# A change to a kernel

A Trainium2 kernel in Tile. Each change is traced through the code before it is run; then its result is given, and at the end why.

## The inputs

From the reference program:

~~~python
D_MODEL = 2048
BATCH = 1
SEQ = 256
DEPTH = 1
GRID_W = 64
CTX_LEN = 256
MLA_HEADS = 8
Q_LORA = 512
KV_LORA = 256
NOPE_DIM = 128
ROPE_DIM = 64
V_DIM = 128
QK_DIM = NOPE_DIM + ROPE_DIM
ROPE_THETA = 10000.0
Q_BLOCK = 128
CHUNK = 128
SGU_GROUPS = 8
SGU_WIDTH = 1024
SGU_GROUP_DIM = SGU_WIDTH // SGU_GROUPS
D_FF = ((8 * D_MODEL // 3 + 255) // 256) * 256
N_BRANCH = 2
N_MOD = 6
EPS = 1e-6
OFF_KVC = Q_LORA
OFF_U = OFF_KVC + KV_LORA + ROPE_DIM
OFF_V = OFF_U + SGU_WIDTH
OFF_GATE = OFF_V + SGU_WIDTH
IN_COLS = OFF_GATE + N_BRANCH * D_MODEL
kernel_name = "hybrid_mla_sgu_prefix_dit_block"
_first_inputs = setup_inputs
_narrow_inputs = setup_inputs
~~~

The reference program's inputs, by name, type and shape:

~~~text
x: float32 [1, 256, 2048]
c: float32 [1, 2048]
ctx: float32 [1, 256, 2048]
c_ctx: float32 [2048]
w_mod: float32 [1, 2048, 12288]
b_mod: float32 [1, 12288]
norm1_g: float32 [1, 2048]
w_in: float32 [1, 2048, 6976]
q_norm_g: float32 [1, 512]
kv_norm_g: float32 [1, 256]
w_uq: float32 [1, 512, 1536]
w_ukv: float32 [1, 256, 2048]
qk_norm_q: float32 [1, 192]
qk_norm_k: float32 [1, 192]
sgu_norm_g: float32 [1, 1024]
sgu_norm_b: float32 [1, 1024]
w_spatial: float32 [1, 8, 128, 128]
b_spatial: float32 [1, 8, 128]
w_br_attn: float32 [1, 1024, 2048]
w_br_sgu: float32 [1, 1024, 2048]
w_out: float32 [1, 2048, 2048]
norm2_g: float32 [1, 2048]
w_ffn_in: float32 [1, 2048, 11264]
w_ffn_out: float32 [1, 5632, 2048]
~~~

## The kernel

This version passes the check below.

~~~python
from contextlib import ExitStack
import numpy as np
import concourse.bass as bass
import concourse.tile as tile
from concourse import mybir
from concourse._compat import with_exitstack
F32 = mybir.dt.float32
F32R = mybir.dt.float32r
AF = mybir.ActivationFunctionType
ALU = mybir.AluOpType
P = 128
D = 2048
KT = D // P
SEQ = 256
CTX = 256
TOK = SEQ + CTX
GRID_W = 64
HEADS = 8
Q_LORA = 512
KV_LORA = 256
NOPE = 128
ROPE = 64
V_DIM = 128
QK_DIM = NOPE + ROPE
CHUNK = 128
GROUPS = 8
SGU_W = 1024
D_FF = 5632
FT = D_FF // P
EPS = 1e-6
OFF_KVC = Q_LORA
OFF_U = OFF_KVC + KV_LORA + ROPE
OFF_V = OFF_U + SGU_W
OFF_GATE = OFF_V + SGU_W
WCOLS = 2048
WHALF = 1024
WPART = 512
RAW_BUFS = 10
MOD2_NOW = ((2, 1), (3, 0), (3, 1))
MOD2_DUE = 7
PM_BUFS = 4
W_BUFS = 8
GATE_RATE = 2.2
ATT_RATE = 2.9
SGU_RATE = 0.0
MOD_RATE = 1.4
KGROUPS = [list(range(a, b)) for a, b in ((0, 2), (2, 4), (4, 6), (6, 8), (8, 12), (12, 16))]
KV_ENDS = [6, 8, 12, 16]
MOD1 = [[0], [1], [2, 3], [4, 5], [6, 7], [8, 9], [10, 11], [12, 13], [14, 15]]
ORDER = "MMCMCCCMCCCCCXMKCMCKCMCKMCCCMCCKCCACCCC"
X2_AT = 8
HOLD_AT = 0
NT_KV, NT_Q, NT_V, NT_U, NT_G = 3, 4, 8, 8, 32
NT_GE = 4
NT_IN = NT_Q + NT_V + NT_U + NT_GE
ATT_GATES = [2, 2, 2, 2, 0, 4, 0, 2]
UQ_GATES = [2, 2, 0, 0, 0, 0]
SGU_GATES = [4, 4]
RW_BMOD, RW_N2, RW_SG, RW_SB, RW_BSP = 0, 16, 20, 22, 24
PR_BMOD = 0
PR_N1 = 96
PR_N2 = PR_N1 + KT
PR_QN = PR_N2 + KT
PR_KVN = PR_QN + 4
PR_GQ = PR_KVN + 2
PR_GK = PR_GQ + 2
PR_END = PR_GK + 2
C_HALF = 2 * P + 2 * SEQ
C_ROW = C_HALF + 2
C_SEL = C_ROW + 4
C_QUAD = C_SEL + 2
CST_END = C_QUAD + P
def in_chunks():
    out = []
    for g, ks in enumerate(KGROUPS):
        c = max(1, (WCOLS // P) // len(ks))
        out += [(g, list(range(i, min(i + c, NT_IN)))) for i in range(0, NT_IN, c)]
    return out
def kv_groups():
    return [list(range(a, b)) for a, b in zip([0] + KV_ENDS, KV_ENDS)]
@with_exitstack
def block_kernel(
    ctx: ExitStack,
    tc: tile.TileContext,
    xT: bass.AP,
    cxT: bass.AP,
    cT: bass.AP,
    prm_d: bass.AP,
    cst_d: bass.AP,
    wmod1: bass.AP,
    wmod2: bass.AP,
    win: bass.AP,
    wkv: bass.AP,
    wgate: bass.AP,
    wuq: bass.AP,
    wuk: bass.AP,
    wuv: bass.AP,
    wsp: bass.AP,
    rows: bass.AP,
    xN: bass.AP,
    wbrs: bass.AP,
    wbra: bass.AP,
    wout: bass.AP,
    wffi: bass.AP,
    wffo: bass.AP,
    out: bass.AP,
):
    nc = tc.nc
    V = nc.vector
    S = nc.scalar
    cp = ctx.enter_context(tc.tile_pool(name="cp", bufs=1))
    wp = ctx.enter_context(tc.tile_pool(name="wp", bufs=W_BUFS))
    gp = ctx.enter_context(tc.tile_pool(name="gp", bufs=60))
    sp = ctx.enter_context(tc.tile_pool(name="sp", bufs=8))
    dp = ctx.enter_context(tc.tile_pool(name="dp", bufs=1, space=bass.MemoryType.DRAM))
    pm = ctx.enter_context(tc.tile_pool(name="pm", bufs=PM_BUFS, space=bass.MemoryType.PSUM))
    pa = ctx.enter_context(tc.tile_pool(name="pa", bufs=8 - PM_BUFS, space=bass.MemoryType.PSUM))
    cnt = [0]
    def uid():
        cnt[0] += 1
        return cnt[0]
    def slot(dt=F32):
        return gp.tile([P, 512], dt, tag="g", name=f"g{uid()}")
    def small(cols, name, bufs=8):
        return sp.tile([P, cols], F32, tag=name, name=f"{name}{uid()}", bufs=bufs)
    def mmbank():
        return pm.tile([P, 512], F32, tag="mm", name=f"mm{uid()}")
    def auxbank():
        return pa.tile([P, 512], F32, tag="aux", name=f"ax{uid()}")
    prm = cp.tile([P, PR_END], F32, name="prm")
    c_sb = cp.tile([P, KT, 2], F32, name="c_sb")
    cst = cp.tile([P, CST_END], F32, name="cst")
    nc.sync.dma_start(c_sb, cT)
    ones = cp.tile([P, P], F32, name="ones")
    V.memset(ones, 1.0)
    ident = cst[:, 0:P]
    perm = cst[:, P:2 * P]
    rcos = cst[:, 2 * P:2 * P + SEQ]
    rsin = cst[:, 2 * P + SEQ:2 * P + 2 * SEQ]
    quad = cst[:, C_QUAD:C_QUAD + P]
    sel2 = cst[:, C_SEL:C_SEL + 2]
    def load_act(src):
        out = []
        for p in range(KT // 2):
            t = slot()
            nc.sync.dma_start(t.rearrange("p (k t) -> p k t", k=2), src[p])
            out.append(t)
        return out
    xs = load_act(xT)
    nc.sync.dma_start(prm, prm_d)
    nc.sync.dma_start(cst, cst_d)
    def pcol(i):
        return prm[:, i:i + 1]
    silw = cp.tile([P, KT * 2 + 32], F32, name="silw")
    V.memset(silw[:, KT * 2:], 0.0)
    sil = silw[:, 0:KT * 2].rearrange("p (k a) -> p k a", a=2)
    S.activation(sil, c_sb, AF.Silu)
    point5 = cp.tile([P, 32], F32, name="point5")
    V.memset(point5, 0.5)
    unit = cp.tile([P, 64], F32, name="unit")
    V.memset(unit, 0.0)
    V.memset(unit[:, 32:33], 1.0)
    b1p = cp.tile([P, KT], F32, name="b1p")
    V.tensor_scalar_add(b1p, prm[:, PR_BMOD + KT:PR_BMOD + 2 * KT], 1.0)
    eps = cp.tile([P, 1], F32, name="eps")
    V.memset(eps, EPS)
    class W:
        def __init__(self, src, ncols, split=True):
            self.raw = []
            self.parts = []
            for s in range(0, ncols, WHALF):
                n = min(WHALF, ncols - s)
                raw = wp.tile([P, WHALF], F32, tag="raw", name=f"raw{uid()}", bufs=RAW_BUFS)
                nc.sync.dma_start(raw[:, :n], src[P * s:P * (s + n)].rearrange("(p f) -> p f", p=P))
                self.raw.append(raw)
                if split:
                    for q in range(0, n, WPART):
                        e = min(WPART, n - q)
                        hi = wp.tile([P, WPART], F32R, tag="whi", name=f"whi{uid()}")
                        lo = wp.tile([P, WPART], F32R, tag="wlo", name=f"wlo{uid()}")
                        S.activation(hi[:, :e], raw[:, q:q + e], AF.Copy)
                        V.tensor_tensor(out=lo[:, :e], in0=raw[:, q:q + e], in1=hi[:, :e].bitcast(F32),
                                        op=ALU.subtract)
                        self.parts.append((hi, lo))
        def cols(self, c0, n=P):
            hi, lo = self.parts[c0 // WPART]
            c0 %= WPART
            return hi[:, c0:c0 + n], lo[:, c0:c0 + n]
    def flat(ap, off, ncols):
        return ap[off:off + P * ncols]
    def mm(out, lhsT, rhs, start=True, stop=True):
        nc.tensor.matmul(out, lhsT, rhs, start=start, stop=stop)
    def mm3(out, a, b, start, stop):
        mm(out, a[0], b[0], start, False)
        mm(out, a[0], b[1], False, False)
        mm(out, a[1], b[0], False, stop)
    def mm_wide(ps, a, act, start, stop):
        if not stop:
            mm(ps, a[0], act, start, False)
            mm(ps[:, 0:256], a[1], act[:, 0:256], False, False)
        else:
            mm(ps[:, 0:256], a[1], act[:, 0:256], start, False)
            mm(ps, a[0], act, False, True)
    def mm_wides(pss, parts, act, start, stop):
        def whole():
            for ps, a in zip(pss, parts):
                mm(ps, a[0], act, start, stop)
        def first():
            for ps, a in zip(pss, parts):
                mm(ps[:, 0:256], a[1], act[:, 0:256], start and stop, False)
        for step in (first, whole) if stop else (whole, first):
            step()
    def row_bcast(i):
        t = slot()
        nc.sync.dma_start(t, rows[i:i + 1, :].to_broadcast([P, 512]))
        return t
    def split_to(dst_hi, dst_lo, src):
        S.activation(dst_hi, src, AF.Copy)
        V.tensor_tensor(out=dst_lo, in0=src, in1=dst_hi.bitcast(F32), op=ALU.subtract)
    def hilo(t):
        return t[:, 0:256], t[:, 256:512]
    def rsqrt(dst, var, n):
        pp = dst.shape[0]
        a = slot()[:pp, :n]
        b = slot()[:pp, :n]
        S.activation(a, var, AF.Sqrt)
        V.reciprocal(a, a)
        V.tensor_tensor(out=b, in0=var, in1=a, op=ALU.mult)
        V.scalar_tensor_tensor(out=b, in0=b, scalar=-0.5, in1=a, op0=ALU.mult, op1=ALU.mult)
        V.scalar_tensor_tensor(out=dst, in0=b, scalar=1.5, in1=a, op0=ALU.add, op1=ALU.mult)
    def rms_rstd(dst, ps, dim, n):
        v = slot()[:dst.shape[0], :n]
        V.tensor_scalar(out=v, in0=ps, scalar1=1.0 / dim, scalar2=EPS, op0=ALU.mult, op1=ALU.add)
        rsqrt(dst, v, n)
    rst = cp.tile([P, TOK], F32, name="rst")
    ssum = auxbank()
    def quads(ps, i, n, lhsT, rhs):
        q = 32 * (i % 4)
        mm(ps[q:q + 32], lhsT, rhs, i < 4, i >= n - 4)
    def stats(tiles, off):
        part = auxbank()
        for p in range(KT // 2):
            sq = slot()
            S.activation(sq, tiles[p], AF.Square)
            for k in range(2):
                quads(part[:, 0:256], 2 * p + k, KT, ones[:, 0:32], sq[:, k * 256:(k + 1) * 256])
        e = slot()
        S.activation(e[:, 0:256], part[:, 0:256], AF.Copy)
        mm(ssum[:, off:off + 256], quad, e[:, 0:256])
        rms_rstd(rst[:, off:off + 256], ssum[:, off:off + 256], D, 256)
    stats(xs, 0)
    hs = {}
    hc = {}
    late = []
    mod1_off = [0]
    def mod1_item(ks):
        n = len(ks)
        ps = auxbank()
        for s in range(2):
            w = W(flat(wmod1, mod1_off[0], KT * n * P), KT * n * P, split=False)
            mod1_off[0] += P * KT * n * P
            per = WHALF // (n * P)
            for k in range(KT):
                quads(ps[:, s * n * P:(s + 1) * n * P], k, KT, silw[:, 2 * k:2 * k + 32],
                      w.raw[k // per][:, k % per * n * P:(k % per + 1) * n * P])
        e = slot()
        S.activation(e[:, :2 * n * P], ps[:, :2 * n * P], AF.Copy)
        mp = auxbank()
        for i in range(2 * n):
            nc.tensor.transpose(mp[:, i * P:(i + 1) * P], e[:, i * P:(i + 1) * P], ident)
        m = small(8, "m1")
        V.tensor_reduce(out=m[:, 0:4 * n].rearrange("p (i s) -> p i s", s=2),
                        in_=mp[:, 0:2 * n * P].rearrange("p (i q s) -> p i s q", i=2 * n, q=4)[:, :, 0:2, :],
                        op=ALU.add, axis=mybir.AxisListType.X)
        def per_ch(c, i):
            return c[:, i + ks[0]:i + ks[0] + n].unsqueeze(2).to_broadcast([P, n, 2])
        def parts(t, i):
            return t[:, 2 * n * i:2 * n * (i + 1)].rearrange("p (j s) -> p j s", j=n)
        sh, sc = parts(m, 0), parts(m, 1)
        V.tensor_tensor(out=sh, in0=sh, in1=per_ch(prm, PR_BMOD), op=ALU.add)
        V.tensor_tensor(out=sc, in0=sc, in1=per_ch(b1p, 0), op=ALU.add)
        V.tensor_tensor(out=sc, in0=sc, in1=per_ch(prm, PR_N1), op=ALU.mult)
        def apply(tiles, store, s):
            hh = slot()[:, :n * 256]
            V.tensor_tensor(out=hh.rearrange("p (k t) -> p k t", k=n),
                            in0=tiles[ks[0] // 2][:, ks[0] % 2 * 256:ks[0] % 2 * 256 + n * 256].rearrange(
                                "p (k t) -> p k t", k=n),
                            in1=rst[:, s * 256:(s + 1) * 256].unsqueeze(1).to_broadcast([P, n, 256]),
                            op=ALU.mult)
            for jj, k in enumerate(ks):
                v = hh[:, jj * 256:(jj + 1) * 256]
                S.activation(v, v, AF.Identity, bias=m[:, 2 * jj + s:2 * jj + s + 1],
                             scale=m[:, 2 * n + 2 * jj + s:2 * n + 1 + 2 * jj + s])
                t = slot(F32R)
                split_to(t[:, 0:256], t[:, 256:512], v)
                store[k] = t
        apply(xs, hs, 0)
        late.append(lambda: apply(cxs, hc, 1))
        if cxs:
            late.pop()()
    sh2 = cp.tile([P, KT], F32, name="sh2")
    g1b, sc2b, g2b = [], [], []
    def mod2_items():
        due = []
        def shift(b):
            c0 = PR_BMOD + 3 * KT + b * 8
            V.tensor_tensor(out=sh2[:, b * 8:(b + 1) * 8], in0=sh2[:, b * 8:(b + 1) * 8], in1=prm[:, c0:c0 + 8],
                            op=ALU.add)
        def finish(s, b, h, t):
            bias = row_bcast(RW_BMOD + s * 4 + 2 * b + h)
            V.tensor_tensor(out=bias, in0=t, in1=bias, op=ALU.add)
            if s == 2:
                n2 = row_bcast(RW_N2 + 2 * b + h)
                V.scalar_tensor_tensor(out=bias, in0=bias, scalar=1.0, in1=n2, op0=ALU.add, op1=ALU.mult)
            (g1b if s == 0 else sc2b if s == 2 else g2b).append(bias)
        for s in (1, 0, 2, 3):
            for b in range(2):
                acc = wp.tile([P, WHALF], F32, tag="acc", name=f"acc{uid()}", bufs=1)
                for k in range(KT):
                    w = W(flat(wmod2, ((s * 2 + b) * KT + k) * P * WHALF, WHALF), WHALF, split=False)
                    if k == 0:
                        V.tensor_scalar_mul(acc, w.raw[0], sil[:, k, 0:1])
                    else:
                        V.scalar_tensor_tensor(out=acc, in0=w.raw[0], scalar=sil[:, k, 0:1], in1=acc,
                                               op0=ALU.mult, op1=ALU.add)
                    if k == MOD2_DUE:
                        for f in due:
                            f()
                        due.clear()
                    if k < KT - 1:
                        yield
                if (s, b) in MOD2_NOW:
                    for h in range(2):
                        ps = auxbank()
                        mm(ps, ones, acc[:, h * 512:(h + 1) * 512])
                        finish(s, b, h, ps)
                    yield
                    continue
                ps = auxbank()
                for q in range(4):
                    mm(ps[32 * q:32 * q + 32, 0:256], ones[:, 0:32], acc[:, 256 * q:256 * q + 256])
                e = slot()
                S.activation(e[:, 0:256], ps[:, 0:256], AF.Copy)
                m_d = dp.tile([4, 256], F32, name=f"m_d{uid()}")
                for q in range(4):
                    nc.gpsimd.dma_start(m_d[q:q + 1, :], e[32 * q:32 * q + 1, 0:256])
                if s == 1:
                    nc.gpsimd.dma_start(sh2[:, b * 8:(b + 1) * 8], m_d.rearrange("q (j p) -> p (q j)", p=P))
                    due.append(lambda b=b: shift(b))
                for h in range(2 if s != 1 else 0):
                    t = slot()
                    nc.gpsimd.dma_start(t.rearrange("p (q f) -> p q f", q=2),
                                        m_d[2 * h:2 * h + 2, :].unsqueeze(0).to_broadcast([P, 2, 256]))
                    due.append(lambda s=s, b=b, h=h, t=t: finish(s, b, h, t))
                yield
    bg = mod2_items()
    bg_state = [0.0, 0]
    def background(rate):
        bg_state[0] += rate
        while bg_state[0] >= 1.0:
            bg_state[0] -= 1.0
            if next(bg, 1) is None:
                bg_state[1] += 1
    def background_until(n):
        while bg_state[1] < n:
            if next(bg, 1) is not None:
                break
            bg_state[1] += 1
    def rotate(dst, t):
        ps = auxbank()
        mm(ps[:, 0:256], perm, t)
        u = slot()[:, 0:256]
        V.tensor_tensor(out=u, in0=ps[:, 0:256], in1=rsin, op=ALU.mult)
        V.tensor_tensor(out=dst, in0=t, in1=rcos, op=ALU.mult)
        V.tensor_tensor(out=dst, in0=dst, in1=u, op=ALU.add)
    qn, kvn = [], []
    kr_sq, krot = slot(), slot()
    def latents(acc_q, acc_kv):
        ps = auxbank()
        for i in range(2):
            sq = slot()
            S.activation(sq, acc_q[i], AF.Square)
            for k in range(2):
                mm(ps[:, 0:256], ones, sq[:, k * 256:(k + 1) * 256], i + k == 0, i + k == 2)
        rq0 = slot()
        rms_rstd(rq0[:, 0:256], ps[:, 0:256], Q_LORA, 256)
        for k in range(4):
            v = slot()[:, 0:256]
            V.scalar_tensor_tensor(out=v, in0=acc_q[k // 2][:, (k % 2) * 256:(k % 2 + 1) * 256],
                                   scalar=pcol(PR_QN + k), in1=rq0[:, 0:256], op0=ALU.mult, op1=ALU.mult)
            t = slot(F32R)
            split_to(t[:, 0:256], t[:, 256:512], v)
            qn.append(t)
        ps = auxbank()
        for k in range(2):
            sq = slot()
            S.activation(sq, acc_kv[k], AF.Square)
            mm(ps, ones, sq, k == 0, k == 1)
        rk0 = slot()
        rms_rstd(rk0, ps, KV_LORA, 512)
        for k in range(2):
            v = slot()
            V.scalar_tensor_tensor(out=v, in0=acc_kv[k], scalar=pcol(PR_KVN + k), in1=rk0,
                                   op0=ALU.mult, op1=ALU.mult)
            hi, lo = slot(F32R), slot(F32R)
            split_to(hi, lo, v)
            kvn.append((hi, lo))
        S.activation(kr_sq, acc_kv[2], AF.Square)
        kg = slot()
        V.tensor_scalar_mul(kg, acc_kv[2], pcol(PR_GK + 1))
        rotate(krot[:, 0:256], kg[:, 0:256])
        V.tensor_copy(krot[:, 256:512], kg[:, 256:512])
    acc = [slot() for _ in range(NT_IN // 2)]
    chunks = in_chunks()
    cxs = []
    ng = len(KGROUPS)
    done = [0]
    off = [0]
    def load_ctx():
        cxs.extend(load_act(cxT))
        stats(cxs, 256)
        for f in late:
            f()
        late.clear()
    pcur = {}
    def in_chunk(g, ts):
        ks = KGROUPS[g]
        nk = len(ks)
        n = len(ts) * nk * P
        w = W(flat(win, off[0], n), n)
        off[0] += P * n
        for ti, t in enumerate(ts):
            i, h = divmod(t, 2)
            if h == 0:
                pcur[i] = mmbank()
            ps = pcur[i]
            for ki, k in enumerate(ks):
                mm3(ps[:, h * 256:(h + 1) * 256], w.cols((ti * nk + ki) * P), hilo(hs[k]),
                    ki == 0, ki == nk - 1)
            if h == 1 and g == 0:
                S.activation(acc[i], ps, AF.Copy)
            elif h == 1:
                V.tensor_tensor(out=acc[i], in0=ps, in1=acc[i], op=ALU.add)
    acc_kv = [slot() for _ in range(NT_KV)]
    koff = [0]
    def kv_chunk(ks):
        nk = len(ks)
        w = W(flat(wkv, koff[0], NT_KV * nk * P), NT_KV * nk * P)
        koff[0] += P * NT_KV * nk * P
        for t in range(NT_KV):
            ps = mmbank()
            for src, o in ((hs, 0), (hc, 256)):
                for ki, k in enumerate(ks):
                    mm3(ps[:, o:o + 256], w.cols((t * nk + ki) * P), hilo(src[k]), ki == 0, ki == nk - 1)
            if ks[0] == 0:
                S.activation(acc_kv[t], ps, AF.Copy)
            else:
                V.tensor_tensor(out=acc_kv[t], in0=ps, in1=acc_kv[t], op=ALU.add)
    todo = {"M": [lambda ks=ks: mod1_item(ks) for ks in MOD1],
            "X": [load_ctx],
            "C": [lambda c=c: in_chunk(*c) for c in chunks],
            "K": [lambda ks=ks: kv_chunk(ks) for ks in kv_groups()],
            "A": [lambda: latents(acc[0:2], acc_kv)]}
    for o in ORDER:
        todo[o].pop(0)()
    acc_v = [acc[2 + i] for i in range(4)]
    acc_u = [acc[6 + i] for i in range(4)]
    gate_a, gate_b = acc[(NT_IN - NT_GE) // 2:], []
    sgo = []
    raw_gates = list(gate_a)
    def sigmoids():
        for d in raw_gates:
            S.activation(d, d, AF.Sigmoid)
        raw_gates.clear()
    def fill_items():
        for i in range((NT_G - NT_GE) // 2):
            d = slot()
            pair = [mmbank(), mmbank()]
            for c in range(2):
                w = W(flat(wgate, (2 * i + c) * P * WCOLS, WCOLS), WCOLS)
                for kk in range(KT // 2):
                    k = c * (KT // 2) + kk
                    mm_wides(pair, [w.cols((2 * kk + h) * P) for h in range(2)], hs[k], k == 0, k == KT - 1)
                if c == 0:
                    yield
            for h, ps in enumerate(pair):
                v = d[:, h * 256:(h + 1) * 256]
                S.activation(v, ps[:, 256:512], AF.Copy)
                V.tensor_tensor(out=v, in0=ps[:, 0:256], in1=v, op=ALU.add)
            raw_gates.append(d)
            (gate_b if i < NT_G // 4 else gate_a).append(d)
            yield
        sigmoids()
        for i in range(8):
            w = W(flat(wbrs, i * P * WCOLS, WCOLS), WCOLS)
            ps = mmbank()
            for j in range(2):
                for k in range(8):
                    mm3(ps[:, j * 256:(j + 1) * 256], w.cols((j * 8 + k) * P), hilo(sgo[k]), k == 0, k == 7)
            V.tensor_tensor(out=gate_b[i], in0=ps, in1=gate_b[i], op=ALU.mult)
            yield
    gi = fill_items()
    def fill(n, rate):
        for _ in range(n):
            if next(gi, 1) is None:
                background(rate)
    sw = [slot() for _ in range(2)]
    for i in range(2):
        nc.sync.dma_start(sw[i], wsp[i])
    sb = [row_bcast(RW_BSP + i) for i in range(2)]
    sg = [row_bcast(RW_SG + i) for i in range(4)]
    for i in range(4):
        S.activation(acc_v[i], acc_v[i], AF.Gelu)
    for i in range(4):
        gelu = S.activation(acc_u[i], acc_u[i], AF.Gelu)
    fill(SGU_GATES[0], SGU_RATE)
    vn = []
    for n in range(2):
        st = small(12, "bst")
        nat = []
        for half in range(2):
            ps = auxbank()
            for i in range(4):
                j = half * 4 + i
                nc.tensor.transpose(ps[:, i * P:(i + 1) * P],
                                    acc_v[j // 2][:, (j % 2) * 256 + n * P:(j % 2) * 256 + (n + 1) * P], ident)
            d = slot()
            S.activation(d, ps, AF.Copy)
            V.bn_stats(out=st[:, half * 6:(half + 1) * 6], in_=d)
            nat.append(d)
        mv = small(2, "bag")
        V.bn_aggr(out=mv, in_=st.rearrange("p (a b) -> p a b", b=6))
        va = small(1, "bva")
        V.tensor_scalar_add(va, mv[:, 1:2], EPS)
        rs = small(1, "brs")
        with tc.issue_after(gelu.ins):
            rsqrt(rs, va, 1)
        for half in range(2):
            d = nat[half]
            V.tensor_scalar(out=d, in0=d, scalar1=mv[:, 0:1], scalar2=rs, op0=ALU.subtract, op1=ALU.mult)
            V.tensor_tensor(out=d, in0=d, in1=sg[half], op=ALU.mult)
            V.tensor_tensor(out=d, in0=d, in1=sg[2 + half], op=ALU.add)
        vn.append(nat)
    fill(SGU_GATES[1], SGU_RATE)
    for g in range(GROUPS):
        ps = auxbank()
        for n in range(2):
            mm(ps[:, n * P:(n + 1) * P], vn[n][g // 4][:, (g % 4) * P:(g % 4 + 1) * P],
               sw[g // 4][:, (g % 4) * P:(g % 4 + 1) * P])
        v = slot()[:, 0:256]
        V.tensor_tensor(out=v.rearrange("p (n t) -> p n t", n=2),
                        in0=ps[:, 0:256].rearrange("p (n t) -> p n t", n=2),
                        in1=sb[g // 4][:, (g % 4) * P:(g % 4 + 1) * P].unsqueeze(1).to_broadcast([P, 2, P]),
                        op=ALU.add)
        V.tensor_tensor(out=v, in0=v, in1=acc_u[g // 2][:, (g % 2) * 256:(g % 2 + 1) * 256], op=ALU.mult)
        t = slot(F32R)
        split_to(t[:, 0:256], t[:, 256:512], v)
        sgo.append(t)
    qnope = []
    qrot = []
    qsq = []
    for c in range(3):
        w = W(flat(wuq, c * P * WCOLS, WCOLS), WCOLS)
        for i in range(2):
            ps = mmbank()
            for h in range(2):
                for k in range(4):
                    mm3(ps[:, h * 256:(h + 1) * 256], w.cols(((2 * i + h) * 4 + k) * P), hilo(qn[k]),
                        k == 0, k == 3)
            sq = slot()
            S.activation(sq, ps, AF.Square)
            qsq.append(sq)
            d = slot()
            if c < 2:
                S.activation(d, ps, AF.Copy, scale=pcol(PR_GQ))
                qnope.append(d)
            else:
                S.activation(d, ps, AF.Copy, scale=pcol(PR_GQ + 1))
                r = slot()
                for h in range(2):
                    rotate(r[:, h * 256:(h + 1) * 256], d[:, h * 256:(h + 1) * 256])
                    qrot.append(r[:, h * 256:(h + 1) * 256])
        fill(UQ_GATES[c], GATE_RATE)
    qs4 = auxbank()
    for e in range(2):
        for p in range(4):
            mm(qs4[32 * p:32 * p + 32, e * 256:(e + 1) * 256], unit[:, 32:64], qsq[p][:, e * 256:(e + 1) * 256],
               True, False)
        for p in range(4):
            mm(qs4[32 * p:32 * p + 32, e * 256:(e + 1) * 256], cst[:, C_HALF + e:C_HALF + e + 32],
               qsq[4 + p // 2][:, (p % 2) * 256:(p % 2 + 1) * 256], False, True)
    q4 = slot()
    S.activation(q4, qs4, AF.Copy)
    qss = auxbank()
    for i in range(4):
        c0 = i % 2 * 256 + i // 2 * P
        mm(qss[:, 4 * i:4 * i + 4], q4[:, c0:c0 + P], cst[:, C_ROW:C_ROW + 4])
    rq = cp.tile([P, 16], F32, name="rq")
    rms_rstd(rq, qss[:, 0:16], QK_DIM, 16)
    nrq = cp.tile([P, 16], F32, name="nrq")
    V.tensor_scalar_mul(rq, rq, QK_DIM ** -0.5)
    V.tensor_scalar_mul(nrq, rq, -1.0)
    fill(UQ_GATES[3], GATE_RATE)
    kss = auxbank()
    for i in range(4):
        mm(kss[32 * i:32 * i + 32, :], point5, kr_sq, True, False)
    kn, ksq = [], []
    w = W(flat(wuk, 0, WCOLS), WCOLS)
    for h in range(HEADS):
        ps = mmbank()
        for k in range(2):
            mm3(ps, w.cols((h * 2 + k) * P), kvn[k], k == 0, k == 1)
        sq = slot()
        S.activation(sq, ps, AF.Square)
        d = slot()
        S.activation(d, ps, AF.Copy, scale=pcol(PR_GK))
        kn.append(d)
        ksq.append(sq)
        if h % 4 == 3:
            for q in range(4):
                mm(kss[32 * q:32 * q + 32, :], unit[:, 32 - h // 4:64 - h // 4], ksq[h - 3 + q], False, h >= 4)
    rk = slot()
    rms_rstd(rk, kss, QK_DIM, 512)
    rk_d = dp.tile([HEADS, TOK], F32, name="rk_d")
    for i in range(4):
        nc.gpsimd.dma_start(rk_d[2 * i:2 * i + 2, :], rk[32 * i:32 * i + 2, :])
    fill(UQ_GATES[4], GATE_RATE)
    vals = []
    w = W(flat(wuv, 0, WCOLS), WCOLS)
    for tt in range(4):
        for half in range(2):
            ps = mmbank()
            for k in range(2):
                a = (kvn[k][0][:, tt * P:(tt + 1) * P], kvn[k][1][:, tt * P:(tt + 1) * P])
                mm3(ps, a, w.cols(k * 1024 + half * 512, 512), k == 0, k == 1)
            d = slot()
            S.activation(d, ps, AF.Copy)
            vals.append(d)
    fill(UQ_GATES[5], GATE_RATE)
    ao = []
    for p in range(HEADS // 2):
        pair = (2 * p, 2 * p + 1)
        rkb, pts = {}, {}
        for h in pair:
            rkb[h] = slot()
            r = 2 * (h % 4) + h // 4
            nc.gpsimd.dma_start(rkb[h], rk_d[r:r + 1, :].to_broadcast([P, 512]))
        for qt in range(2):
            ps = [auxbank(), auxbank()]
            for e, h in enumerate(pair):
                mm(ps[e], qnope[p][:, e * 256 + qt * P:e * 256 + (qt + 1) * P], kn[h], True, False)
            for e in range(2):
                rows64 = slice(e * ROPE, (e + 1) * ROPE)
                mm(ps[e], qrot[p][rows64, qt * P:(qt + 1) * P], krot[rows64, :], False, True)
            for e, h in enumerate(pair):
                t = slot()
                mx = small(1, "mx")
                V.tensor_tensor_reduce(out=t, in0=ps[e], in1=rkb[h], scale=1.0, scalar=-3.0e38,
                                       op0=ALU.mult, op1=ALU.max, accum_out=mx)
                col = qt * 8 + e * 4 + p
                nb = small(1, "nb")
                V.tensor_tensor(out=nb, in0=mx, in1=nrq[:, col:col + 1], op=ALU.mult)
                sm = small(1, "sm")
                exp = S.activation(t, t, AF.Exp, bias=nb, scale=rq[:, col:col + 1], accum_out=sm)
                V.reciprocal(sm, sm)
                V.tensor_scalar_mul(t, t, sm)
                tp = auxbank()
                for k in range(4):
                    nc.tensor.transpose(tp[:, k * P:(k + 1) * P], t[:, k * P:(k + 1) * P], ident)
                pt = slot()
                S.activation(pt, tp, AF.Copy)
                pts[h, qt] = pt
            fill(ATT_GATES[2 * p + qt], ATT_RATE)
        for h in pair:
            ops = auxbank()
            for qt in range(2):
                for k in range(4):
                    mm(ops[:, qt * P:(qt + 1) * P], vals[k * 2 + h // 4][:, (h % 4) * P:(h % 4 + 1) * P],
                       pts[h, qt][:, k * P:(k + 1) * P], k == 0, k == 3)
            t = slot(F32R)
            split_to(t[:, 0:256], t[:, 256:512], ops[:, 0:256])
            ao.append(t)
    xn = [[slot() for _ in range(4)] for _ in range(2)]
    for tt in range(2):
        for cb in range(4):
            nc.sync.dma_start(xn[tt][cb], xN[tt * P:(tt + 1) * P, cb * 512:(cb + 1) * 512])
    with tc.issue_after(exp.ins):
        sigmoids()
    fill(40, MOD_RATE)
    mg = []
    for i in range(8):
        w = W(flat(wbra, i * P * WCOLS, WCOLS), WCOLS)
        ps = mmbank()
        for j in range(2):
            for k in range(8):
                mm3(ps[:, j * 256:(j + 1) * 256], w.cols((j * 8 + k) * P), hilo(ao[k]), k == 0, k == 7)
        V.tensor_tensor(out=gate_a[i], in0=ps, in1=gate_a[i], op=ALU.mult)
        V.tensor_tensor(out=gate_a[i], in0=gate_a[i], in1=gate_b[i], op=ALU.add)
        for j in range(2):
            t = slot(F32R)
            split_to(t[:, 0:256], t[:, 256:512], gate_a[i][:, j * 256:(j + 1) * 256])
            mg.append(t)
        background(MOD_RATE)
    def project(src, w_d, cb, nk, rate, last=1):
        ps = [mmbank(), mmbank()]
        c = 0
        while c < nk // 4:
            n = last if c == nk // 4 - last else 1
            ws = [W(flat(w_d, (cb * (nk // 4) + c + i) * P * WCOLS, WCOLS), WCOLS) for i in range(n)]
            order = [(i, tt) for i in range(4 * n) for tt in range(2)]
            if c + n == nk // 4:
                order.sort(key=lambda o: o[1])
            for i, tt in order:
                k = c * 4 + i
                a = (src[k][:, tt * P:(tt + 1) * P], src[k][:, 256 + tt * P:256 + (tt + 1) * P])
                mm3(ps[tt], a, ws[i // 4].cols(i % 4 * 512, 512), k == 0, k == nk - 1)
            for _ in range(n):
                background(rate)
            c += n
        return ps
    ss = cp.tile([P, 2, 4], F32, name="ss")
    xg = [[None] * 4, [None] * 4]
    def scaled(cb, tt):
        xg[tt][cb] = slot()
        V.tensor_tensor(out=xg[tt][cb], in0=xn[tt][cb], in1=sc2b[cb], op=ALU.mult)
    for cb in range(4):
        if cb == 3:
            background_until(96)
            for i in range(3):
                for tt in range(2):
                    scaled(i, tt)
            most = []
            for tt in range(2):
                m = small(1, "most", 2)
                V.tensor_reduce(out=m, in_=ss[:, tt, 0:3], op=ALU.add, axis=mybir.AxisListType.X)
                V.tensor_scalar(out=m, in0=m, scalar1=1.0 / D, scalar2=EPS, op0=ALU.mult, op1=ALU.add)
                most.append(m)
            warm = small(1, "warm", 1)
            S.activation(warm, most[1], AF.Sqrt)
        ps = project(mg, wout, cb, KT, MOD_RATE if cb < 3 else 0.0, 2 if cb == 3 else 1)
        for tt in range(2):
            t = slot()
            V.tensor_tensor(out=t, in0=ps[tt], in1=g1b[cb], op=ALU.mult)
            xv = xn[tt][cb]
            V.tensor_tensor(out=xv, in0=t, in1=xv, op=ALU.add)
            S.activation(t, xv, AF.Square, accum_out=ss[:, tt, cb:cb + 1])
    dg = []
    for tt in range(2):
        a, b = small(1, "ra", 2), small(1, "rb", 2)
        S.activation(a, ss[:, tt, 3:4], AF.Sqrt, bias=most[tt], scale=1.0 / D)
        var = small(1, "s2", 2)
        V.scalar_tensor_tensor(out=var, in0=ss[:, tt, 3:4], scalar=1.0 / D, in1=most[tt], op0=ALU.mult, op1=ALU.add)
        V.reciprocal(a, a)
        V.tensor_tensor(out=b, in0=var, in1=a, op=ALU.mult)
        V.scalar_tensor_tensor(out=b, in0=b, scalar=-0.5, in1=a, op0=ALU.mult, op1=ALU.mult)
        V.scalar_tensor_tensor(out=b, in0=b, scalar=1.5, in1=a, op0=ALU.add, op1=ALU.mult)
        d = sp.tile([P, P], F32, tag="dg", name=f"dg{uid()}", bufs=2)
        ready = V.tensor_scalar_mul(d, ident, b)
        dg.append(d)
    with tc.issue_after(ready.ins):
        for tt in range(2):
            scaled(3, tt)
    h2 = []
    norm_ps = {}
    def turned(kps, tt):
        for kp in kps:
            if tt == 0:
                norm_ps[kp] = auxbank()
            for jj in range(2):
                k = 2 * kp + jj
                mm(norm_ps[kp][:, jj * 256 + tt * P:jj * 256 + (tt + 1) * P],
                   xg[tt][k // 4][:, (k % 4) * P:(k % 4 + 1) * P], dg[tt])
    turned(range(4), 0)
    for kp in range(KT // 2):
        if kp >= 4:
            turned([kp], 0)
        turned([kp], 1)
        ps = norm_ps[kp]
        for jj in range(2):
            k = 2 * kp + jj
            pv = ps[:, jj * 256:(jj + 1) * 256]
            t = slot(F32R)
            hi = S.activation(t[:, 0:256], pv, AF.Identity, bias=sh2[:, k:k + 1])
            lo = V.scalar_tensor_tensor(out=t[:, 256:512], in0=pv, scalar=sh2[:, k:k + 1],
                                        in1=t[:, 0:256].bitcast(F32), op0=ALU.add, op1=ALU.subtract)
            if k == HOLD_AT:
                hold = [hi, lo]
            h2.append(t)
    hid = []
    x2 = {}
    for f in range(FT):
        if f == X2_AT:
            for tt in range(2):
                for cb in range(0, 4, 2):
                    t = wp.tile([P, WHALF], F32, tag="raw", name=f"x2{uid()}", bufs=RAW_BUFS)
                    for i in range(2):
                        x2[tt, cb + i] = t[:, i * 512:(i + 1) * 512]
                        S.activation(x2[tt, cb + i], xn[tt][cb + i], AF.Copy)
        v = slot()
        pair = [mmbank(), mmbank()]
        for c in range(2):
            with ExitStack() as held:
                for i in hold if 2 * f + c == 1 else []:
                    held.enter_context(tc.issue_after(i.ins))
                w = W(flat(wffi, (2 * f + c) * P * WCOLS, WCOLS), WCOLS)
            for kk in range(KT // 2):
                k = c * (KT // 2) + kk
                mm_wides(pair, [w.cols((2 * kk + s) * P) for s in range(2)], h2[k], k == 0, k == KT - 1)
        for s, ps in enumerate(pair):
            d = v[:, s * 256:(s + 1) * 256]
            S.activation(d, ps[:, 256:512], AF.Copy)
            V.tensor_tensor(out=d, in0=ps[:, 0:256], in1=d, op=ALU.add)
        S.activation(v[:, 0:256], v[:, 0:256], AF.Silu)
        V.tensor_tensor(out=v[:, 0:256], in0=v[:, 256:512], in1=v[:, 0:256], op=ALU.mult)
        t = slot(F32R)
        split_to(t[:, 0:256], t[:, 256:512], v[:, 0:256])
        hid.append(t)
    for cb in range(4):
        ps = project(hid, wffo, cb, FT, 1.45)
        background_until(96 + 16 * (cb // 2 + 1))
        for tt in range(2):
            t = slot()
            for h in range(0, 512, 256):
                V.tensor_tensor(out=t[:, h:h + 256], in0=ps[tt][:, h:h + 256], in1=g2b[cb][:, h:h + 256], op=ALU.mult)
                V.tensor_tensor(out=t[:, h:h + 256], in0=t[:, h:h + 256], in1=x2[tt, cb][:, h:h + 256], op=ALU.add)
                nc.sync.dma_start(out[tt * P:(tt + 1) * P, cb * 512 + h:cb * 512 + h + 256], t[:, h:h + 256])
def _chunk(a):
    a = a.reshape(P, -1)
    return [np.ascontiguousarray(a[:, i:i + WHALF]).reshape(-1) for i in range(0, a.shape[1], WHALF)]
def _nat(w):
    K, N = w.shape
    a = w.reshape(K // 512, 4, P, N // 512, 512)
    return np.concatenate([
        x for n in range(N // 512) for k in range(K // 512) for x in _chunk(a[k, :, :, n].transpose(1, 0, 2))])
def _pack(w, ktiles, groups):
    K, N = w.shape
    a = w.reshape(K // P, P, N // P, P)
    return np.concatenate([
        x for g in groups for x in _chunk(a[:, :, g][ktiles].transpose(1, 2, 0, 3))])
def _layout(inp):
    f = np.float32
    inp = {k: np.asarray(v) for k, v in inp.items()}
    o = {}
    def actT(a):
        return np.ascontiguousarray(a.T.reshape(KT // 2, 2, P, a.shape[0]).transpose(0, 2, 1, 3))
    o["xT"] = actT(inp["x"][0])
    o["cxT"] = actT(inp["ctx"][0])
    cc = np.stack([inp["c"][0], inp["c_ctx"]], axis=-1)
    o["cT"] = np.ascontiguousarray(cc.reshape(KT, P, 2).transpose(1, 0, 2))
    def cols(v):
        return v.reshape(-1, P).T
    gq, gk = inp["qk_norm_q"][0], inp["qk_norm_k"][0]
    o["prm"] = np.ascontiguousarray(np.concatenate([
        cols(inp["b_mod"][0]), cols(inp["norm1_g"][0]), cols(inp["norm2_g"][0]),
        cols(inp["q_norm_g"][0]), cols(inp["kv_norm_g"][0]),
        cols(gq[:NOPE]), cols(np.tile(gq[NOPE:], 2)),
        cols(gk[:NOPE]), cols(np.tile(gk[NOPE:], 2))], axis=1))
    q = ROPE // 4
    perm = np.zeros((P, P), f)
    for p in range(P):
        b, r = divmod(p, 2 * q)
        perm[b * 2 * q + (r + q) % (2 * q), p] = 1.0
    sel_half = np.zeros((P, 2), f)
    sel_half[:ROPE, 0] = 1.0
    sel_half[ROPE:, 1] = 1.0
    sel_row = np.zeros((P, 4), f)
    sel_row[np.arange(0, P, 32), np.arange(4)] = 1.0
    sel2 = np.zeros((P, 2), f)
    sel2[0::32, 0] = 1.0
    sel2[1::32, 1] = 1.0
    quad = np.zeros((P, P), f)
    quad[0::32] = 1.0
    n = np.arange(SEQ)
    nf = ROPE // 4
    freqs = (f(10000.0) ** (-np.arange(nf, dtype=f) / f(nf))).astype(f)
    row = (n // GRID_W).astype(f)[:, None] * freqs[None, :]
    col = (n % GRID_W).astype(f)[:, None] * freqs[None, :]
    cosb, sinb = [], []
    for ang in (row, col):
        c, s = np.cos(ang).astype(f).T, np.sin(ang).astype(f).T
        cosb += [c, c]
        sinb += [-s, s]
    cosb = np.concatenate(cosb * 2, axis=0)
    sinb = np.concatenate(sinb * 2, axis=0)
    o["cst"] = np.ascontiguousarray(np.concatenate([
        np.eye(P, dtype=f), perm, cosb, sinb, sel_half, sel_row, sel2, quad], axis=1).astype(f))
    wm = inp["w_mod"][0]
    allk = list(range(KT))
    w1 = wm[:, :2 * D].reshape(KT, P, 2, KT, P)
    o["wmod1"] = np.concatenate([
        x for ks in MOD1 for s in range(2) for x in _chunk(w1[:, :, s, ks].transpose(1, 0, 2, 3))])
    w2 = wm[:, 2 * D:].reshape(KT, P, 4, 2, WHALF)
    o["wmod2"] = np.ascontiguousarray(w2.transpose(2, 3, 0, 1, 4)).reshape(-1)
    wi = inp["w_in"][0]
    kr = wi[:, OFF_KVC + KV_LORA:OFF_U]
    kv = np.concatenate([wi[:, OFF_KVC:OFF_KVC + KV_LORA], kr, kr], axis=1)
    o["wkv"] = np.concatenate([_pack(kv, ks, [list(range(NT_KV))]) for ks in kv_groups()])
    ge = OFF_GATE + NT_GE * P
    wg = np.concatenate([wi[:, OFF_GATE + D:], wi[:, ge:OFF_GATE + D]], axis=1)
    wg = wg.reshape(2, KT // 2, P, (NT_G - NT_GE) // 2, 2, P)
    o["wgate"] = np.concatenate([
        x for i in range((NT_G - NT_GE) // 2) for c in range(2) for x in _chunk(wg[c, :, :, i].transpose(1, 0, 2, 3))])
    a = np.concatenate([wi[:, :OFF_KVC], wi[:, OFF_V:OFF_GATE], wi[:, OFF_U:OFF_V], wi[:, OFF_GATE:ge]], axis=1)
    a = a.reshape(KT, P, NT_IN, P)
    o["win"] = np.concatenate([
        x for g, ts in in_chunks() for x in _chunk(a[KGROUPS[g]][:, :, ts].transpose(1, 2, 0, 3))])
    wq = inp["w_uq"][0].reshape(Q_LORA, HEADS, QK_DIM)
    wq = np.concatenate([wq[:, :, :NOPE].reshape(Q_LORA, -1), wq[:, :, NOPE:].reshape(Q_LORA, -1)], axis=1)
    o["wuq"] = _pack(wq, list(range(4)), [list(range(4 * c, 4 * c + 4)) for c in range(3)])
    wk = inp["w_ukv"][0].reshape(KV_LORA, HEADS, NOPE + V_DIM)
    o["wuk"] = _pack(wk[:, :, :NOPE].reshape(KV_LORA, -1), [0, 1], [list(range(8))])
    o["wuv"] = np.concatenate(_chunk(wk[:, :, NOPE:].reshape(2, P, HEADS * V_DIM).transpose(1, 0, 2)))
    ws = inp["w_spatial"][0].transpose(2, 0, 1)
    o["wsp"] = np.ascontiguousarray(ws.reshape(P, 2, 512).transpose(1, 0, 2))
    o["rows"] = np.ascontiguousarray(np.concatenate([
        inp["b_mod"][0][2 * D:], inp["norm2_g"][0], inp["sgu_norm_g"][0], inp["sgu_norm_b"][0],
        inp["b_spatial"][0].reshape(-1)]).reshape(-1, 512))
    o["xN"] = np.ascontiguousarray(inp["x"][0])
    pairs = [[2 * i, 2 * i + 1] for i in range(8)]
    o["wbrs"] = _pack(inp["w_br_sgu"][0], list(range(8)), pairs)
    o["wbra"] = _pack(inp["w_br_attn"][0], list(range(8)), pairs)
    o["wout"] = _nat(inp["w_out"][0])
    wf = inp["w_ffn_in"][0].reshape(2, KT // 2, P, 2, FT, P)
    o["wffi"] = np.concatenate([
        x for t in range(FT) for c in range(2) for x in _chunk(wf[c, :, :, :, t].transpose(1, 0, 2, 3))])
    o["wffo"] = _nat(inp["w_ffn_out"][0])
    return o
_INS = ["xT", "cxT", "cT", "prm", "cst", "wmod1", "wmod2", "win", "wkv", "wgate", "wuq", "wuk", "wuv", "wsp", "rows", "xN",
        "wbrs", "wbra", "wout", "wffi", "wffo"]
def kernel(**inputs):
    import numpy as _np
    import concourse.bacc as _bacc
    import concourse.tile as _tile
    from concourse import mybir as _mybir
    from concourse.bass_utils import run_bass_kernel_spmd as _run
    laid = _layout(inputs)
    nc = _bacc.Bacc("TRN2", target_bir_lowering=False, num_devices=1)
    arrays, args = {}, []
    for name in _INS:
        a = _np.ascontiguousarray(laid[name])
        arrays[f"in_{name}_dram"] = a
        args.append(nc.dram_tensor(f"in_{name}_dram", a.shape, _mybir.dt.from_np(a.dtype), kind="ExternalInput").ap())
    args.append(nc.dram_tensor("out_0_dram", (SEQ, D), _mybir.dt.from_np(_np.dtype("float32")),
                               kind="ExternalOutput").ap())
    with _tile.TileContext(nc) as tc:
        block_kernel(tc, *args)
    r = _run(nc, [arrays], core_ids=[0])
    return r.results[0]["out_0_dram"].reshape(1, SEQ, D)
~~~

## The check

Each version is built for the chip and then run in the instruction-level simulator with its race detector on. The run must end, and the outputs must be finite and agree with the reference within bounds. A version can fail by a data race, a semaphore race, a deadlock, NaN or inf, wrong values, a read of memory that it has not written, or a refusal by the build. The simulator fills memory that was never written with NaN and refuses most reads of bytes that still belong to an earlier tile. Tile gives a tile its slot at its first write; tiles of one tag take their slots in the order in which the code first writes them, while other ready work may be reordered; a deadlock over slots is found when the kernel is built.

## Change 1, to the kernel above

~~~diff
--- before.py
+++ after.py
@@ -624,6 +624,13 @@
     rk_d = dp.tile([HEADS, TOK], F32, name="rk_d")
     for i in range(4):
         nc.gpsimd.dma_start(rk_d[2 * i:2 * i + 2, :], rk[32 * i:32 * i + 2, :])
+    rkb = {}
+    def key_rows(p):
+        for h in (2 * p, 2 * p + 1):
+            rkb[h] = slot()
+            r = 2 * (h % 4) + h // 4
+            nc.gpsimd.dma_start(rkb[h], rk_d[r:r + 1, :].to_broadcast([P, 512]))
+    key_rows(0)
     fill(UQ_GATES[4], GATE_RATE)
     vals = []
     w = W(flat(wuv, 0, WCOLS), WCOLS)
@@ -640,11 +647,9 @@
     ao = []
     for p in range(HEADS // 2):
         pair = (2 * p, 2 * p + 1)
-        rkb, pts = {}, {}
-        for h in pair:
-            rkb[h] = slot()
-            r = 2 * (h % 4) + h // 4
-            nc.gpsimd.dma_start(rkb[h], rk_d[r:r + 1, :].to_broadcast([P, 512]))
+        pts = {}
+        if p + 1 < HEADS // 2:
+            key_rows(p + 1)
         for qt in range(2):
             ps = [auxbank(), auxbank()]
             for e, h in enumerate(pair):
~~~

### Trace

1. The diff, hunk by hunk.
 - Hunk 1, after the four writes of `rk_d`: adds the dict `rkb` and `key_rows(p)`, which takes two `slot()` tiles (tag "g", pool `gp`, 60 bufs, [128,512] F32), each filled by a gpsimd DMA from row r of `rk_d`. `key_rows(0)` runs before `fill(UQ_GATES[4], ...)`.
 - Hunk 2, in the head-pair loop: drops the local `rkb` and its loads, keeps `pts = {}`, and calls `key_rows(p + 1)` for p = 0, 1, 2 before that pair's score matmuls.

2. Names and indices. `key_rows` closes over `rkb`, `slot`, `rk_d` and `nc`; none is rebound later. The inner `r` and `h` are local. Calls: key_rows(0) gives heads 0, 1; at p=0 heads 2, 3; at p=1 heads 4, 5; at p=2 heads 6, 7; at p=3 the guard 4 < 4 is false. Each head is loaded once, ahead of `in1=rkb[h]`. Rows: h=0 gives 0, h=1 gives 2, h=4 gives 1, h=7 gives 2·3+1 = 7, as before. Values are unchanged.

3. Does the first load read `rk_d` before it is written? Writes are rows 2i:2i+2 for i=0..3, covering all 8 rows, traced before `key_rows(0)`. `rk_d` is a DRAM pool tile, so Tile tracks the read after write and adds the semaphore wait. The Trainium skill's DMA page says same-queue DMAs are not ordered without a completion wait; that wait is Tile's here, as in the old order. No race follows.

4. Slots. Tag "g" holds 60 tiles, and first writes occur in code order. The change makes two tiles live earlier. Does the live set plus new tiles exceed 60 at a point where the release lies later in the order? Counting long-lived tiles at key_rows(0):
 - hs: 16 tiles, read by `fill_items` until its gate part ends.
 - acc: NT_IN = 24, so 12 tiles; acc[0:2] dead after latents; acc_v and acc_u dead after SGU. gate_a's initial acc[10:12] = 2 live.
 - fill_items gates, 14 in all. SGU 8 steps, UQ 4 steps: 12 next calls, two per gate, so 6 complete.
 - sgo: 8. qn: 4, dead after wuq. kvn: 2 pairs = 4, live through wuv. krot: 1. kr_sq: dead after kss.
 - qnope 4, qrot 2 tiles; qsq 6 dead. kn 8; ksq 8 dead after kss; rk 1 until the rk_d writes.
 Sum: 16+2+6+8+4+1+4+2+8 = 51. `rkb` adds 2: 53. bg: has `background` begun? It runs only when gi is exhausted, so no mod2 tiles exist yet.

5. Values: vals adds 8 tiles while kvn (4) is still read. In code order the eight are written with kvn live until tt=3: 53+8 = 61 against 60, where the old order had 51+8 = 59. Can the eighth vals tile be written? Each kvn tile is read at every tt and half, the last read belonging to the matmul of vals[7]. The eighth evacuation comes after its own matmuls, so kvn may already be released once those end, before `S.activation(d, ps, AF.Copy)` of vals[7] needs its slot. At vals[6] the count is 53+7 = 60, which fits exactly. At vals[7], kvn's last readers precede the writer and depend on no "g" slot, so four slots free: 57. UQ_GATES[4] and [5] are 0, adding none. This point just fits.

6. Attention. After wuv: 53 − 4 + 8 = 57 with rkb[0,1]. Old: 55. At p=0, key_rows(1) adds 2: 59. In the qt loop, e=0: t takes one: 60. `pt = slot()` is written after the transposes into `tp`, which are t's last readers; t is released, so pt takes its place: 60 holding pts[0,0]. Then e=1: `t = slot()` needs a 61st slot. Which could be freed first? rkb[0] is still read at qt=1; rkb[1] at qt=0 and 1; hs is needed by later gates; qnope[0], kn, krot, vals are needed later; qrot tile 0 covers pairs 0, 1; sgo waits for wbrs; gates persist.

7. Recheck of the 51. hs: are all 16 still needed? Each gate uses k 0..15, and 8 gates remain, the next being fill(ATT_GATES[0]=2) after this point. gate count: gate_a initial 2, plus 6 full d. vn, sw, sb, sg are dead after the group loop; xs, cxs, hc dead earlier. qrot: r tiles for i=0,1 at c=2, two. Old order at this moment: 55, t/pt reach pts 4 by qt=1. Before qt=1 the gate in ATT_GATES[0] adds d: 55+2+1 = 58, then pts 3, 4 with t reaches 60 at most: 58+1 (t) = 59, pt 59, next t 60, pt 60. The passing code thus peaks exactly at 60, which agrees with the count and the pool size.

8. For the changed code, at p=0, qt=0, e=1: live 57+2+1 = 60, and t's first write waits for a slot. Every holder's release depends on an instruction after that t in the same tag order or on it: rkb[0] on qt=1's reduce, whose output is a later "g" tile. No earlier release exists, so the scheduler cannot place it.

9. Weighing: DRAM ordering, indices and values close; slot exhaustion is certain on every schedule because first writes keep code order. Forecast: a deadlock over "g" slots found when the kernel is built, at the second head's `t` of pair 0.

Verdict before the run: it deadlocks (chance of passing: 6 in 100).

### Result

The version deadlocked.

~~~text
DeadlockException: Deadlock detected!
Tile acc1007_4833 (needed by I-4836, InstTensorScalarPtr from kernel.py::322) is waiting for a slot of tag 'acc' of pool 'wp' (bufs=1); all of that tag's slots are held by acc773_3907.
Tile g940_4576 (needed by I-4578, InstCustomDveAnt from kernel.py::663) is waiting for a slot of tag 'g' of pool 'gp' (bufs=60); all of that tag's slots are held by g144_729, g145_733, g24_160, g260_1273, g261_1277, g308_1570, g309_1574, g35_171, g362_1855, g363_1859, g36_172, g403_2102, g404_2106, g457_2399, g458_2403, g49_230, g59_287, g608_3188, g631_3299, g674_3480, g697_3591, g722_3708, g725_3717, g728_3726, g731_3735, g734_3744, g737_3753, g740_3762, g743_3771, g756_3821, g759_3850, g760_3852, g800_4023, g803_4052, g804_4054, g844_4226, g852_4268, g876_4352, g879_4363, g87_430, g882_4374 [cut]
Tile mm1043_4969 (needed by I-4991, InstMatmult from kernel.py::192) is waiting for a slot of tag 'mm' of pool 'pm' (bufs=4); all of that tag's slots are held by mm947_4593, mm948_4594, mm990_4760, mm991_4761.
Tile raw1088_5139 (needed by I-5140, InstDMACopy from kernel.py::174) is waiting for a slot of tag 'raw' of pool 'wp' (bufs=10); all of that tag's slots are held by raw1008_4834, raw1019_4893, raw1020_4896, raw1021_4899, raw1055_5023, raw1056_5026, raw1057_5029, raw1068_5088, raw1069_5092, raw1070_5095.
If the tiles on a line above must be live at the same time, raise bufs= for their tag or give some of them another tag.
  line 950, in kernel: with _tile.TileContext(nc) as tc:
~~~

## Trying a fix

Step 8 found this: `g940` is the second head's `t` at `p=0`, `qt=0`, facing 60 holders of tag "g" in the printed, cut message. The other three lines follow. `key_rows(p + 1)` must come after the pair's last score reads, which release its own rows.

~~~diff
--- before.py
+++ after.py
@@ -649,6 +649,4 @@
         pair = (2 * p, 2 * p + 1)
         pts = {}
-        if p + 1 < HEADS // 2:
-            key_rows(p + 1)
         for qt in range(2):
             ps = [auxbank(), auxbank()]
@@ -677,4 +675,6 @@
                 pts[h, qt] = pt
             fill(ATT_GATES[2 * p + qt], ATT_RATE)
+        if p + 1 < HEADS // 2:
+            key_rows(p + 1)
         for h in pair:
             ops = auxbank()
~~~

Only one pair's rows are now live during the scores, as in the passing kernel, and later rows still load ahead of the previous pair's value matmuls. A tight point is pair 1: 59 slots are live after its scores, so two more make 61. The value matmuls can release `pts` first, since they need only "aux" banks and no later "g" tile. The early `key_rows(0)` already got its slots. A pass is likely. Chance of passing: 88 in 100.

The patched version passed the check.

The pass confirms that moving `key_rows(p + 1)` below the scores removes the deadlock; the patched version was not run on a chip. It does not test the slot totals. "60 holders" is bufs=60; 41 names are printed. The patch cures the fault for the check. Later pairs' loads lose their overlap with the previous pair's scores. The try's "must" is too strong: the message also names a larger `bufs=` or another tag. Its "59" holds only if it includes the `e` of `mod2_items`, written by the 32nd background item in the last `fill` of pair 1. Otherwise 58 tiles are live, since `qrot` tile 0 is released too, and two more make 60. The DMAs that copy `e` to `m_d` release it, so the new rows need not wait for `pts`.

## Why change 1 failed

The deciding rule, stated with the check, is that first writes of a tag keep code order. It binds "aux" too: the qt=1 score matmuls would free `kn[0]`, `kn[1]` and `qnope[0]`, but their banks are first written after this head's `tp`, which needs its `t`. Before the change one pair of `rkb` tiles was live here, which left two slots more.

On a chip. The build stops while the instructions are being ordered, so no program exists and nothing reaches a chip.

The trace in hindsight. Right cause: steps 6 and 8 decided it. Step 4 is false: "It runs only when gi is exhausted, so no mod2 tiles exist yet". `next(gi, 1)` gives None on a yield, so `background` runs on each of the 4 UQ steps (2.2 × 4, 8 items), and acc773 is a mod2 tile; no mod2 "g" tile exists yet, so 51 stands. Step 7 is false: "Old order at this moment: 55" omits pair 0's own `rkb`, so it is 57, and "55+2+1 = 58" is 57+2+1 = 60, reached at the gate's `d`. The qt=1 matmuls then free three tiles. Step 8 asserted the blocked release without naming the "aux" order. In the patched version the two new rows for pair 2 need at most one release, that of `e`, whose readers need no later "g" tile.

To carry over. When a load is moved one loop trip earlier in a pool shared by one tag, count the live tiles at each first write of that trip, including generator-produced tiles, and check whether the releasing reads are themselves queued behind that write through another tag.
